# A change to a kernel

A Trainium2 kernel in Tile. Each change is traced through the code before it is run; then its result is given, and at the end why.

## The inputs

From the reference program:

~~~python
D_MODEL = 1024
BATCH = 1
SEQ = 1024
DEPTH = 1
DEC_BATCH = 8
DEC_SEQ = 8
PAST_LEN = 8192
PAGE_SIZE = 128
N_MEM = 256
D_A = 384
D_B = 384
N_XHEADS = 4
XHEAD_DIM = 64
D_X = N_XHEADS * XHEAD_DIM
D_MIX = D_A + D_B + D_X
CONV_A = 3
CONV_B = 31
SPLIT_SIZES = (D_A, D_A, D_A, D_A, D_B, D_B, D_B, D_X, D_X)
D_IN = 4 * D_A + 3 * D_B + 2 * D_X
EPS = 1e-6
kernel_name = "hybrid_shortconv_conformer_memxattn_step"
_first_inputs = setup_inputs
_narrow_inputs = setup_inputs
~~~

The reference program's inputs, by name, type and shape:

~~~text
x_prompt: float32 [1, 1024, 1024]
x_sample: float32 [8, 8, 1024]
state_conv_a: float32 [1, 8, 2, 384]
state_conv_b: float32 [1, 8, 30, 384]
cache_mem_k: float32 [1, 8, 256, 4, 64]
cache_mem_v: float32 [1, 8, 256, 4, 64]
mem_prompt: float32 [1, 256, 1024]
g_norm: float32 [1, 1024]
w_in: float32 [1, 1024, 3200]
w_conv_a: float32 [1, 3, 384]
b_conv_a: float32 [1, 384]
w_conv_b: float32 [1, 31, 384]
b_conv_b: float32 [1, 384]
ln_g: float32 [1, 384]
ln_b: float32 [1, 384]
w_out: float32 [1, 1024, 1024]
g_mem: float32 [1, 1024]
w_mem_k: float32 [1, 1024, 256]
w_mem_v: float32 [1, 1024, 256]
g_final: float32 [1024]
~~~

## The kernel

This version passes the check below. Parts that the changes do not touch are left out, as marked.

~~~python
from collections import deque
from contextlib import ExitStack
import concourse.bass as bass
import concourse.tile as tile
from concourse import mybir
from concourse._compat import with_exitstack
from concourse.masks import make_identity
F32 = mybir.dt.float32
F32R = mybir.dt.float32r
AF = mybir.ActivationFunctionType
ALU = mybir.AluOpType
AX = mybir.AxisListType
D = 1024
KT = 8
SEQ = 1024
NB = 8
NS = 64
NT = SEQ + NS
NMEM = 256
EPS = 1e-6
SCALE = 0.125
NBIG = 45
A0, A1, A2, A3, A4, A5 = 2, 9, 5, 3, 3, 1
S0, S1, S2, S3 = 4, 7, 6, 2
L0, L1, L2 = 1, 3, 2
T1, T2, T3 = 2, 2, 3
TAPPRI = 100
WARM = 8
HEAD = [(0, 256), (256, 256), (512, 256), (768, 320)]
REST = [(0, 384), (384, 384), (768, 320)]
NHEAD = 4
RAW = 512
@with_exitstack
def hybrid_trunk_kernel(
    ctx: ExitStack,
    tc: tile.TileContext,
    x_prompt, x_sample, state_conv_a, state_conv_b, cache_mem_k, cache_mem_v, mem_prompt,
    g_norm, w_in, w_conv_a, b_conv_a, w_conv_b, b_conv_b, ln_g, ln_b, w_out, g_mem,
    w_mem_k, w_mem_v, g_final,
    y_prompt, y_sample, nca_p, ncb_p, nmk, nmv, nca_s, ncb_s,
):
    nc = tc.nc
    S, G, T = nc.scalar, nc.gpsimd, nc.tensor
    last_v = [None]
    class Vector:
        def __getattr__(self, op):
            f = getattr(nc.vector, op)
            def call(*a, **k):
                r = f(*a, **k)
                last_v[0] = r.ins
                return r
            return call
    V = Vector()
    cst = ctx.enter_context(tc.tile_pool(name="cst", bufs=1))
    sml = ctx.enter_context(tc.tile_pool(name="sml", bufs=3))
    big = ctx.enter_context(tc.tile_pool(name="big", bufs=NBIG))
    mmp = ctx.enter_context(tc.tile_pool(name="mmp", bufs=4, space=bass.MemoryType.PSUM))
    sdp = ctx.enter_context(tc.tile_pool(name="sdp", bufs=4, space=bass.MemoryType.PSUM))
    uid = [0]
    def nm(s):
        uid[0] += 1
        return f"{s}_{uid[0]}"
    def B(s, dt=F32, cols=NT):
        return big.tile([128, cols], dt, tag="b", name=nm(s))
    def SD():
        return sdp.tile([128, 512], F32, tag="s", name=nm("sd"))
    def MM():
        return mmp.tile([128, 512], F32, tag="m", name=nm("mm"))
    def SM(s, cols):
        return sml.tile([128, cols], F32, tag=f"{s}{cols}", name=nm(s))
    pe_t, dve_t = [0.0], [0.0]
    steps, taps = deque(), deque()
    def mm(out, lhsT, rhs, start, stop, cost):
        T.matmul(out, lhsT, rhs, start=start, stop=stop)
        pe_t[0] += cost
    def mm3(out, lhs, rhs, n, first, last):
        mm(out, lhs[0], rhs[0], first, last, max(n / 2.4, 107))
    def tr(out, in_, n):
        T.transpose(out, in_, ident[:n, :n])
        pe_t[0] += 107
    def dv(ns):
        dve_t[0] += ns
    def run_taps(n):
        if not taps:
            return
        anchor = last_v[0]
        with tc.issue_after(anchor), tc.high_priority(offset=-TAPPRI):
            for _ in range(min(n, len(taps))):
                taps.popleft()()
    def taps_per(n):
        return 3 if n < NHEAD else T1 if n < 11 else T2 if n < 13 else T3
    def side():
        if steps:
            f = steps.popleft()
            if f is not None:
                f()
    def mk(f, *a):
        return lambda: f(*a)
    def flush_steps():
        while steps:
            side()
    epst = cst.tile([128, 1], F32, name="epst")
    warm = cst.tile([128, 1], F32, name="warm")
    ident = cst.tile([128, 128], F32, name="ident")
    identr = cst.tile([128, 128], F32R, name="identr")
    graw = cst.tile([8, 128], F32, name="graw")
    gT = cst.tile([128, 16], F32, name="gT")
    prm = [cst.tile([128, 54], F32, name=f"prm{j}") for j in range(3)]
    u_s = [cst.tile([128, 334], F32, name=f"us{j}") for j in range(3)]
    s_s = [cst.tile([128, 82], F32, name=f"ss{j}") for j in range(3)]
    qblk = cst.tile([128, 2, NB, 32], F32, name="qblk")
    gf = [None]
    def rstd_chain(ss, n, mean_n, rows=128):
        y = SM("y", n)
        S.activation(y[:rows], ss, AF.Sqrt, bias=epst[:rows], scale=1.0 / mean_n)
        v = SM("v", n)
        V.tensor_scalar(v[:rows], ss, 1.0 / mean_n, EPS, ALU.mult, ALU.add)
        y0 = SM("y0", n)
        V.reciprocal(y0[:rows], y[:rows])
        t = SM("t", n)
        V.tensor_tensor(t[:rows], y0[:rows], v[:rows], ALU.mult)
        t2 = SM("t2", n)
        V.tensor_tensor(t2[:rows], t[:rows], y0[:rows], ALU.mult)
        t3 = SM("t3", n)
        V.tensor_scalar(t3[:rows], t2[:rows], -0.5, 1.5, ALU.mult, ALU.add)
        dv(800)
        return y0, t3
    hh = [None] * KT
    hl = [None] * KT
    xt = [None] * 9
    xrows = [128] * 8 + [64]
    xcols = [i * 128 for i in range(9)]
    groups = [[0, 1], [2, 3], [4, 5], [6, 7, 8]]
    def x_src(i):
        return x_prompt[0, i * 128:(i + 1) * 128, :] if i < 8 else x_sample.rearrange("b t d -> (b t) d")
    def x_load(i):
        xt[i] = xt[i] or B("x", cols=D)
        if xrows[i] < 128:
            G.memset(xt[i][xrows[i]:], 0.0)
        nc.sync.dma_start(xt[i][:xrows[i]], x_src(i))
    class Norm:
        def __init__(self, ts, rows):
            self.ts, self.rows, self.n = ts, rows, len(ts)
            self.ss = SM("ss", self.n)
            if min(rows) < 128:
                G.memset(self.ss, 1.0)
        def square(self, i):
            r = self.rows[i]
            junk = B("junk", cols=D)
            S.activation(junk[:r], self.ts[i][:r], AF.Square, accum_out=self.ss[:r, i:i + 1])
        def square_v(self, i):
            junk = B("junk", cols=D)
            V.tensor_tensor_reduce(
                junk, self.ts[i], self.ts[i], 1.0, 0.0, ALU.mult, ALU.add, self.ss[:, i:i + 1]
            )
            dv(1130)
        def chain(self):
            self.y0, self.t3 = rstd_chain(self.ss, self.n, D)
        def factor(self):
            self.f = SM("f", self.n)
            V.tensor_tensor(self.f, self.y0, self.t3, ALU.mult)
        def scale_act(self, i):
            r, t = self.rows[i], self.ts[i]
            S.activation(t[:r], t[:r], AF.Copy, scale=self.f[:r, i:i + 1])
        def scale(self, i, eng=None):
            r, t = self.rows[i], self.ts[i]
            (eng or V).tensor_scalar(t[:r], t[:r], self.y0[:r, i:i + 1], self.t3[:r, i:i + 1], ALU.mult, ALU.mult)
            if eng is None:
                dv(660)
    def x_half(i, h, q):
        if h == 0:
            xt[i] = B("x", cols=D)
        q.dma_start(xt[i][:, h * 512:h * 512 + 512], x_src(i)[:, h * 512:h * 512 + 512])
    def rescale(k):
        a, b = hh[k][:, :RAW], hl[k][:, :RAW]
        t = B("t", cols=RAW)
        V.tensor_tensor(t, a.bitcast(F32), b.bitcast(F32), ALU.add)
        V.tensor_tensor(t, t, rrow[0][:, RAW:], ALU.mult)
        S.copy(a, t)
        V.tensor_sub(b, t, a.bitcast(F32))
        dv(1900)
    def gm_T():
        ps = SD()
        T.transpose(ps[:, 0:8], graw, ident[:8, :8])
        V.tensor_copy(gT[:, 8:16], ps[:, 0:8])
    def x_T(c, k):
        x_ev(c, k, x_tr(c, k))
    def x_tr(c, k):
        off, n = HEAD[c]
        ps = SD()
        for i in groups[c]:
            o = xcols[i] - off
            tr(ps[:, o:o + 128], xt[i][:, k * 128:(k + 1) * 128], 128)
        return ps
    def x_ev(c, k, ps):
        x_ev_hi(c, k, ps)
        x_ev_lo(c, k, ps)
    def x_ev_hi(c, k, ps):
        off, n = HEAD[c]
        S.activation(hh[k][:, off:off + n], ps[:, :n], AF.Copy, scale=gT[:, k:k + 1])
    def x_ev_lo(c, k, ps):
        off, n = HEAD[c]
        V.scalar_tensor_tensor(
            hl[k][:, off:off + n], ps[:, :n], gT[:, k:k + 1],
            hh[k][:, off:off + n].bitcast(F32), ALU.mult, ALU.subtract,
        )
        dv(n / 0.96 + 130)
# ... lines 208 to 216 left out
    NCT = len(order)
    raw, whi, wlo = {}, {}, {}
    hrw, hwh, hwl = [None] * 4, [None] * 4, [None] * 4
    def hsl(k):
        return slice((k % 2) * 512, (k % 2) * 512 + 512)
    def hw_load(k, q=nc.sync):
        if k % 2 == 0:
            hrw[k // 2] = B("wr", cols=D)
        c0 = order[0][2] * 128
        q.dma_start(hrw[k // 2][:, hsl(k)], w_in[0, k * 128:(k + 1) * 128, c0:c0 + 512])
    def hw_hi(k, copy):
        if k % 2 == 0:
            hwh[k // 2] = B("wh", F32R, D)
            hwl[k // 2] = B("wl", F32R, D)
        c0 = (k % 2) * 512
        for a in (range(c0, c0 + 512, 256) if k == 0 else ()):
            copy(hwh[0][:, a:a + 256], hrw[0][:, a:a + 256])
        if k:
            copy(hwh[k // 2][:, hsl(k)], hrw[k // 2][:, hsl(k)])
    def hw_lo(k):
        V.tensor_sub(hwl[k // 2][:, hsl(k)], hrw[k // 2][:, hsl(k)], hwh[k // 2][:, hsl(k)].bitcast(F32))
        dv(602)
    def w_block(n, k, lo):
        if n < NHEAD:
            o = (k % 2) * 512 + n * 128
            return (hwl if lo else hwh)[k // 2][:, o:o + 128]
        return (wlo if lo else whi)[n][:, k * 128:(k + 1) * 128]
    def w_load(n):
        if n >= NCT:
            return
        c0 = order[n][2] * 128
        raw[n] = B("wr", cols=D)
        nc.sync.dma_start(
            raw[n].rearrange("p (k c) -> p k c", k=KT),
            w_in[0, :, c0:c0 + 128].rearrange("(k p) c -> p k c", p=128),
        )
    def split(dst_hi, dst_lo, src, a, b):
        S.copy(dst_hi[:, a:b], src[:, a:b])
        V.tensor_sub(dst_lo[:, a:b], src[:, a:b], dst_hi[:, a:b].bitcast(F32))
        dv((b - a) / 0.96 + 69)
    def w_hi(n, copy):
        whi[n] = B("wh", F32R, D)
        wlo[n] = B("wl", F32R, D)
        for a in (0, 512):
            copy(whi[n][:, a:a + 512], raw[n][:, a:a + 512])
    def w_lo(n):
        for a in (0, 512):
            V.tensor_sub(wlo[n][:, a:a + 512], raw[n][:, a:a + 512], whi[n][:, a:a + 512].bitcast(F32))
            dv(602)
    def w_split(n, half):
        if n >= NCT:
            return
        if half == 0:
            whi[n] = B("wh", F32R, D)
            wlo[n] = B("wl", F32R, D)
        split(whi[n], wlo[n], raw[n], half * 512, half * 512 + 512)
# ... lines 273 to 275 left out
    def tb(ap):
        return ap.rearrange("p (b t) -> p t b", b=NB)
    def queue_taps(j):
        w = prm[j][:, W31:W31 + 31]
        def tap(k):
            if k == 0:
                accB[j] = B("accB")
            acc = accB[j][:, :SEQ]
            src = u_p[j][:, k:k + SEQ]
            if k == 0:
                V.tensor_scalar(acc, src, w[:, 0:1], prm[j][:, BB:BB + 1], ALU.mult, ALU.add)
            else:
                V.scalar_tensor_tensor(acc, src, w[:, k:k + 1], acc, ALU.mult, ALU.add)
            dv(1200)
        reds = []
        def products(k0, nk):
            pr = B("prod", cols=D)
            p3 = pr[:, :nk * NS].rearrange("p (k i) -> p k i", i=NS)
            for k in range(nk):
                src = u_s[j][:, (k0 + k) * NB:(k0 + k) * NB + NS]
                S.activation(p3[:, k, :], src, AF.Copy, scale=w[:, k0 + k:k0 + k + 1])
            r = sml.tile([128, NS], F32, tag="red", name=nm("red"), bufs=2)
            V.reduce_sum(r, pr[:, :nk * NS].rearrange("p (k i) -> p i k", i=NS), axis=AX.X)
            dv(1000)
            reds.append(r)
        def total():
            V.scalar_tensor_tensor(
                tb(accB[j][:, SEQ:]), reds[0].rearrange("p (t b) -> p t b", b=NB), prm[j][:, BB:BB + 1],
                reds[1].rearrange("p (t b) -> p t b", b=NB), ALU.add, ALU.add,
            )
            dv(200)
        for k in range(31):
            taps.append(mk(tap, k))
            if k == 10:
                taps.append(mk(products, 0, 16))
            if k == 20:
                taps.append(mk(products, 16, 15))
        taps.append(total)
    sig = [None] * 3
    s_p = [None] * 3
    cgt = [None]
    tA = [None] * 3
    Q = [None] * 4
    aO = [None] * 2
    mh, ml = [None] * KT, [None] * KT
    ms = [None]
    def chunks(n):
        return HEAD if n < NHEAD else REST
    def pieces(ch):
        off, n = ch
        np_ = min(off + n, SEQ) - off
        return off, n, np_, n - np_
    rawc, rrow = [False], [None]
    def take(dst, ps, off, n):
        if rawc[0]:
            V.tensor_tensor(dst, ps[:, :n], rrow[0][:, RAW + off:RAW + off + n], ALU.mult)
            dv(n / 0.96 + 70)
        else:
            S.copy(dst, ps[:, :n])
    def us_new(j):
        return u_s[j][:, 240:304].rearrange("p (t b) -> p t b", b=NB)
    def ev_a(c, ps, j):
        off, n, p, s = pieces(c)
        if c[0] == 0:
            u_p[j] = B("u")
            G.memset(u_p[j][:, 0:30], 0.0)
        take(u_p[j][:, 30 + off:30 + off + p], ps, off, p)
        if s:
            S.copy(us_new(j), tb(ps[:, p:n]))
    def ev_g(c, ps, j):
        off, n, p, s = pieces(c)
        if c[0] == 0:
            sig[j] = B("sig")
        if j == 0:
            take(sig[j][:, off:off + n], ps, off, n)
            if s:
                S.activation(sig[0], sig[0], AF.Sigmoid)
                V.tensor_tensor(u_p[0][:, 30:30 + SEQ], u_p[0][:, 30:30 + SEQ], sig[0][:, :SEQ], ALU.mult)
                dv(1140)
        else:
            S.activation(sig[j][:, off:off + n], ps[:, :n], AF.Sigmoid)
            u = u_p[j][:, 30 + off:30 + off + p]
# ... lines 358 to 362 left out
            dv(250)
            queue_taps(j)
    def ev_q(c, ps, j):
        off, n, p, s = pieces(c)
        if c[0] == 0:
            for i in range(2):
                Q[2 * j + i] = B("Q", F32R, SEQ)
        qs = [(Q[2 * j + i], slice(64 * i, 64 * i + 64), slice(64 - 64 * i, 128 - 64 * i)) for i in range(2)]
        for i, (q, a, b) in enumerate(qs):
            S.copy(q[a, off:off + p], ps[a, :p])
            if s:
                h = 2 * j + i
                S.copy(qblk[a, j, :, h * 8:h * 8 + 8], ps[a, p:n].rearrange("p (b t) -> p b t", b=NB))
        for q, a, b in qs:
            V.tensor_sub(q[b, off:off + p], ps[a, :p], q[a, off:off + p].bitcast(F32))
            dv(p / 0.96 + 70)
    def ev_cg(c, ps, j):
        off, n, _, _ = pieces(c)
        if c[0] == 0:
            cgt[0] = B("cg")
        take(cgt[0][:, off:off + n], ps, off, n)
    def ev_v(c, ps, j):
        off, n, p, s = pieces(c)
        if c[0] == 0:
            s_p[j] = B("s")
            G.memset(s_p[j][:, 0:2], 0.0)
        V.tensor_tensor(s_p[j][:, 2 + off:2 + off + p], ps[:, :p], cgt[0][:, off:off + p], ALU.mult)
        dv(p / 0.96 + 70)
        if s:
            V.tensor_tensor(
                s_s[j][:, 16:80].rearrange("p (t b) -> p t b", b=NB),
                tb(ps[:, p:n]), tb(cgt[0][:, SEQ:NT]), ALU.mult,
            )
            V.tensor_copy(s_s[j][:, 80:82], s_p[j][:, SEQ:SEQ + 2])
            conv_a(j)
    def conv_a(j):
        if True:
# ... lines 400 to 403 left out
            def ssl(k):
                return s_s[j][:, k * NB:k * NB + NS].rearrange("p (t b) -> p t b", b=NB)
            V.tensor_scalar(o, s_p[j][:, 0:SEQ], ws[0], b, ALU.mult, ALU.add)
            V.tensor_scalar(os_, ssl(0), ws[0], b, ALU.mult, ALU.add)
            for k in (1, 2):
                V.scalar_tensor_tensor(o, s_p[j][:, k:k + SEQ], ws[k], o, ALU.mult, ALU.add)
                V.scalar_tensor_tensor(os_, ssl(k), ws[k], os_, ALU.mult, ALU.add)
            dv(4000)
    def ev_bg(c, ps, j):
        off, n, _, _ = pieces(c)
        V.tensor_tensor(tA[j][:, off:off + n], ps[:, :n], tA[j][:, off:off + n], ALU.mult)
        dv(n / 0.96 + 70)
    sz = [None]
    def ev_z(c, ps, kk, src):
        off, n, p, s = pieces(c)
        if c[0] == 0:
            sz[0] = B("sz")
            mh[kk] = B("mh", F32R, SEQ)
            ml[kk] = B("ml", F32R, SEQ)
        m = src[:, off:off + n]
        S.activation(sz[0][:, off:off + n], ps[:, :n], AF.Silu)
        V.tensor_tensor(m, sz[0][:, off:off + n], m, ALU.mult)
# ... lines 426 to 434 left out
    def evac(n, c, ps):
        kind, j, _ = order[n]
        c = chunks(n)[c]
        rawc[0] = n < NHEAD and c[0] < RAW
        if kind == "zA":
            ev_z(c, ps, j, tA[j])
        elif kind == "zB":
            ev_z(c, ps, 3 + j, accB[j])
        elif kind == "zX":
            ev_z(c, ps, 6 + j, aO[j])
        else:
            {"g": ev_g, "a": ev_a, "q": ev_q, "cg": ev_cg, "v": ev_v, "bg": ev_bg}[kind](c, ps, j)
    def pass_k(n, c, ps, p, k, last=2):
        off, N = chunks(n)[c]
        h = hl if p == 2 else hh
        mm(
            ps[:, :N], w_block(n, k, p == 1), h[k][:, off:off + N],
            p == 0 and k == 0, p == last and k == KT - 1, N / 2.4,
        )
    def pass_(n, c, ps, p):
        for k in range(KT):
            pass_k(n, c, ps, p, k)
            if k in (3, 7):
                side()
    def proj(n, c):
        ps = MM()
        for p in range(3):
            pass_(n, c, ps, p)
        evac(n, c, ps)
        run_taps(taps_per(n))
    stb = [None] * 2
    prw = [None]
    def load_params():
# ... lines 468 to 481 left out
        G.memset(qblk, 0.0)
    def params_T(j):
        ps = SD()
        cs = slice(j * 128, j * 128 + 128)
# ... lines 486 to 501 left out
    wm = {}
    kv = [None]
    kvv = [None]
    KH, KL = [None], [None]
    def mem_load():
        for i in range(2):
            mt[i] = B("mem", cols=D)
            nc.sync.dma_start(mt[i], mem_prompt[0, i * 128:(i + 1) * 128, :])
    def mem_norm():
        n = Norm(mt, [128, 128])
        for i in range(2):
            n.square(i)
        n.chain()
        for i in range(2):
            n.scale(i)
    def mem_T(k2):
        if k2 == 0:
            for s in ("h0", "h1", "l0", "l1"):
                mT[s] = B("mT", F32R, D)
        ps = SD()
        for a in range(2):
            k = 2 * k2 + a
            for i in range(2):
                tr(ps[:, a * 256 + i * 128:a * 256 + i * 128 + 128], mt[i][:, k * 128:(k + 1) * 128], 128)
        for a in range(2):
            k = 2 * k2 + a
            hi = mT[f"h{k // 4}"][:, (k % 4) * 256:(k % 4) * 256 + 256]
            lo = mT[f"l{k // 4}"][:, (k % 4) * 256:(k % 4) * 256 + 256]
            p = ps[:, a * 256:a * 256 + 256]
            S.activation(hi, p, AF.Copy, scale=gT[:, 8 + k:9 + k])
            V.scalar_tensor_tensor(lo, p, gT[:, 8 + k:9 + k], hi.bitcast(F32), ALU.mult, ALU.subtract)
            dv(400)
    def wm_load(q):
        wm["r", q] = B("wmr", cols=D)
        r = wm["r", q].rearrange("p (a c) -> p a c", a=2)
        nc.sync.dma_start(r[:, :, 0:256], w_mem_k[0, q * 256:q * 256 + 256, :].rearrange("(a p) c -> p a c", p=128))
        nc.sync.dma_start(r[:, :, 256:512], w_mem_v[0, q * 256:q * 256 + 256, :].rearrange("(a p) c -> p a c", p=128))
    def wm_split(q, half):
        if half == 0:
            wm["h", q] = B("wmh", F32R, D)
            wm["l", q] = B("wml", F32R, D)
        split(wm["h", q], wm["l", q], wm["r", q], half * 512, half * 512 + 512)
    kvps = [None] * 2
    def kv_mm(q, i):
        if q == 0:
            kvps[i] = SD()
        for a in range(2):
            k = 2 * q + a
            for wk, hk in (("h", "h"), ("l", "h"), ("h", "l")):
                mm(
                    kvps[i], mT[f"{hk}{k // 4}"][:, (k % 4) * 256 + i * 128:(k % 4) * 256 + i * 128 + 128],
                    wm[wk, q][:, a * 512:a * 512 + 512],
                    k == 0 and wk == "h" and hk == "h", k == KT - 1 and hk == "l", 216,
                )
    def kv_ev(i):
        if i == 0:
            kv[0] = B("kv", cols=D)
            kvv[0] = B("kd", cols=D)
        S.copy(kv[0][:, i * 512:i * 512 + 512], kvps[i])
        for r in range(2):
            V.tensor_copy(
                kvv[0][:, i * 512:i * 512 + 512].rearrange("p (h r d) -> p h r d", h=4, r=2)[:, :, r, :],
                kvps[i][:, 0:256].rearrange("p (h d) -> p h d", h=4),
            )
        dv(700)
        nc.sync.dma_start(nmk[0, 0, i * 128:i * 128 + 128].rearrange("m h d -> m (h d)"), kv[0][:, i * 512:i * 512 + 256])
        nc.sync.dma_start(nmv[0, 0, i * 128:i * 128 + 128].rearrange("m h d -> m (h d)"), kv[0][:, i * 512 + 256:i * 512 + 512])
    def k_T(hp):
        if hp == 0:
            KH[0] = B("KH", F32R, D)
            KL[0] = B("KL", F32R, D)
        ps = SD()
        for a in range(2):
            for i in range(2):
                h = 2 * hp + a
                tr(ps[:, a * 256 + i * 128:a * 256 + i * 128 + 128], kvv[0][:, i * 512 + h * 128:i * 512 + h * 128 + 128], 128)
        sl = slice(hp * 512, hp * 512 + 512)
        S.copy(KH[0][:, sl], ps)
        V.tensor_sub(KL[0][:, sl], ps, KH[0][:, sl].bitcast(F32))
        dv(600)
    P_, PT, mx_, sm_ = {}, {}, {}, {}
    def at_scores(i):
        if i == 0:
            for p in range(2):
                aO[p] = B("aO")
        tk = slice(i * 128, i * 128 + 128)
        P_[i] = B("P", cols=D)
        mx = SM("mx", 4)
        nb = SM("nb", 4)
        sm_[i] = SM("sm", 4)
        bank = []
        for hp in range(2):
            ps = SD()
            bank.append(ps)
            for a in range(2):
                h = 2 * hp + a
                for n, kk in enumerate((KH[0], KL[0])):
                    mm(ps[:, a * 256:a * 256 + 256], Q[h][:, tk], kk[:, h * 256:h * 256 + 256], n == 0, n == 1, 109)
            V.reduce_max(mx[:, 2 * hp:2 * hp + 2], ps.rearrange("p (a b) -> p a b", a=2), axis=AX.X)
        V.tensor_scalar(nb, mx, -SCALE, None, ALU.mult)
        dv(1300)
        for h in range(4):
            S.activation(
                P_[i][:, h * 256:h * 256 + 256], bank[h // 2][:, (h % 2) * 256:(h % 2) * 256 + 256],
                AF.Exp, bias=nb[:, h:h + 1], scale=SCALE, accum_out=sm_[i][:, h:h + 1],
            )
    def at_norm(i):
        rc = SM("rc", 4)
        V.reciprocal(rc, sm_[i])
        dv(100)
        for h in range(4):
            p = P_[i][:, h * 256:h * 256 + 256]
            S.activation(p, p, AF.Copy, scale=rc[:, h:h + 1])
    def at_T(i):
        PT[i] = B("PT", cols=D)
        for q in range(2):
            ps = SD()
            for a in range(4):
                c = (q * 4 + a) * 128
                tr(ps[:, a * 128:a * 128 + 128], P_[i][:, c:c + 128], 128)
            S.copy(PT[i][:, q * 512:q * 512 + 512], ps)
    def at_pv(i):
        banks = [SD(), SD()]
        for hp in range(2):
            for t in range(4):
                for m in range(2):
                    for a in range(2):
                        h = 2 * hp + a
                        mm(
                            banks[hp][a * 64:a * 64 + 64, t * 128:t * 128 + 128],
                            kv[0][:, m * 512 + 256 + h * 64:m * 512 + 256 + h * 64 + 64],
                            PT[i + t][:, (h * 2 + m) * 128:(h * 2 + m) * 128 + 128],
                            m == 0, m == 1, 57,
                        )
        for hp in range(2):
            S.copy(aO[hp][:, i * 128:i * 128 + 512], banks[hp])
    kc, vc, KTs, Os, Pts = {}, {}, {}, {}, {}
    def c_load(g, p):
        b0 = g * 4 + 2 * p
        for d, src in ((kc, cache_mem_k), (vc, cache_mem_v)):
            d[g, p] = B("cache", cols=D)
            for i in range(2):
                nc.sync.dma_start(
                    d[g, p][:, i * 512:i * 512 + 512].rearrange("p (m c) -> p m c", m=2),
                    src[0, b0 + i].rearrange("(m p) h d -> p m (h d)", p=128),
                )
    def sa_T(g, bp, p):
        if bp == 0:
            KTs[g, p] = B("KTs", cols=D)
        ps = SD()
        for i in range(2):
            for m in range(2):
                c = (i * 2 + m)
                tr(ps[:, c * 128:c * 128 + 128], kc[g, bp][:, c * 256 + p * 128:c * 256 + p * 128 + 128], 128)
        o = KTs[g, p][:, bp * 512:bp * 512 + 512]
        S.copy(o, ps)
    def sa_scores():
        banks = [SD(), SD()]
        for g in range(2):
            for p in range(2):
                for b in range(4):
                    mm(
                        banks[g][b * 32:b * 32 + 32, 0:256], qblk[:, p, g * 4 + b, :],
                        KTs[g, p][:, b * 256:b * 256 + 256], p == 0, p == 1, 55,
                    )
        for g in range(2):
            ps = banks[g]
            mx, nb = SM("mx", 1), SM("nb", 1)
            P_["s", g] = B("Ps", cols=256)
            sm_["s", g] = SM("sm", 1)
            V.reduce_max(mx, ps[:, 0:256], axis=AX.X)
            V.tensor_scalar(nb, mx, -SCALE, None, ALU.mult)
            S.activation(P_["s", g], ps[:, 0:256], AF.Exp, bias=nb, scale=SCALE, accum_out=sm_["s", g])
            dv(500)
    def sa_norm(g):
        rc = SM("rc", 1)
        V.reciprocal(rc, sm_["s", g])
        V.tensor_scalar(P_["s", g], P_["s", g], rc, None, ALU.mult)
        dv(400)
    def sa_pT(g):
        ps = SD()
        for m in range(2):
            tr(ps[:, m * 128:m * 128 + 128], P_["s", g][:, m * 128:m * 128 + 128], 128)
        Pts[g] = B("Pts", cols=256)
        V.tensor_copy(Pts[g], ps[:, 0:256])
        dv(330)
    def sa_pv():
        banks = [SD(), SD()]
        for g in range(2):
            for m in range(2):
                for b in range(4):
                    mm(
                        banks[g][b * 32:b * 32 + 32, 0:256],
                        Pts[g][:, m * 128 + b * 32:m * 128 + b * 32 + 32],
                        vc[g, b // 2][:, (b % 2) * 512 + m * 256:(b % 2) * 512 + m * 256 + 256],
                        m == 0, m == 1, 55,
                    )
        for g in range(2):
            Os[g] = B("Os", cols=256)
            S.copy(Os[g], banks[g][:, 0:256])
    def sa_out(g):
        ps = SD()
        for p in range(2):
            tr(ps[:, p * 128:p * 128 + 128], Os[g][:, p * 128:p * 128 + 128], 128)
        for p in range(2):
            for i in range(2):
                h = 2 * p + i
                r = slice(i * 64, i * 64 + 64)
                V.tensor_copy(
                    aO[p][r, SEQ + g * 32:SEQ + g * 32 + 32].rearrange("p (b t) -> p b t", b=4),
# ... lines 712 to 714 left out
    def st_out():
        tb_ = B("ncb", cols=384)
        ta = B("nca", cols=384)
        ps = SD()
        for j in range(3):
            T.transpose(ps[:, j * 128:j * 128 + 128], u_s[j][:, 206:334], ident)
        pe_t[0] += 321
        S.copy(tb_, ps[:, :384])
        ps = SD()
# ... lines 724 to 744 left out
        ps = SD()
# ... lines 746 to 752 left out
    def ln_mean():
        lst["nmu"] = SM("lnnmu", 9)
        V.tensor_scalar(lst["nmu"], lst["sum"], -1.0 / 384, None, ALU.mult)
        dv(100)
    def ln_sq(i):
        t = lnx[i // 2][:, (i % 2) * 384:(i % 2) * 384 + 384]
        junk = SD()
        S.activation(junk[:, :384], t, AF.Square, bias=lst["nmu"][:, i:i + 1], accum_out=lst["sq"][:, i:i + 1])
    def ln_rstd():
        y0, t3 = rstd_chain(lst["sq"], 9, 384)
        lst["r"] = SM("lnr", 9)
        V.tensor_tensor(lst["r"], y0, t3, ALU.mult)
    def ln_scale(i):
        t = lnx[i // 2][:, (i % 2) * 384:(i % 2) * 384 + 384]
        V.tensor_scalar(t, t, lst["nmu"][:, i:i + 1], lst["r"][:, i:i + 1], ALU.add, ALU.mult)
        dv(330)
    def ln_out(j, g):
        ps = SD()
        for n, i in enumerate(((0, 1, 2, 3), (4, 5, 6, 7), (8,))[g]):
            o = (i % 2) * 384 + j * 128
            tr(ps[:, n * 128:n * 128 + 128], lnx[i // 2][:, o:o + 128], 128)
        src = ps if g < 2 else ps[:, 64:128]
        n = 512 if g < 2 else NS
        S.activation(
            accB[j][:, g * 512:g * 512 + n], src, AF.Silu,
            bias=prm[j][:, LB:LB + 1], scale=prm[j][:, LG:LG + 1],
        )
    worder = [0, 1, 2, 6, 7, 3, 4, 5]
    wo_r, wo_h, wo_l = {}, {}, {}
    def wo_load(k):
        wo_r[k] = B("wor", cols=D)
        nc.sync.dma_start(wo_r[k], w_out[0, k * 128:(k + 1) * 128, :])
    def wo_split(k, half):
        if half == 0:
            wo_h[k] = B("woh", F32R, D)
            wo_l[k] = B("wol", F32R, D)
        split(wo_h[k], wo_l[k], wo_r[k], half * 512, half * 512 + 512)
    def out_tile(i, hook=None):
# ... lines 791 to 793 left out
        banks = [MM(), MM()]
# ... lines 795 to 815 left out
        s1 = SM("os1", 1)
        V.tensor_tensor(s1[:rows], ss[:rows, 0:1], ss[:rows, 1:2], ALU.add)
        y0, t3 = rstd_chain(s1[:rows], 1, D, rows)
        dst = y_sample.rearrange("b t d -> (b t) d") if sample else y_prompt[0, i * 128:i * 128 + 128, :]
        r = SM("r", 1)
        V.tensor_tensor(r[:rows], y0[:rows], t3[:rows], ALU.mult)
        V.scalar_tensor_tensor(xr[:rows], xr[:rows], r[:rows], gf[0][:rows, :D], ALU.mult, ALU.mult)
        nc.sync.dma_start(dst, xr[:rows])
    def out_mm(bank, i, n, k, cs, last):
        w = cs.stop - cs.start
        a, b = mh[k][:, i * 128:i * 128 + 128], ml[k][:, i * 128:i * 128 + 128]
        mm(bank[:, :w], a, wo_h[k][:, cs], n == 0, False, w / 2.4)
        mm(bank[:, :w], b, wo_h[k][:, cs], False, False, w / 2.4)
        mm(bank[:, :w], a, wo_l[k][:, cs], False, last, w / 2.4)
    def out_last(i):
# ... lines 831 to 833 left out
        pre = SM("opre", 1)
        parts = [slice(0, 512), slice(512, 768), slice(768, 1024)]
        rh, rl = B("rh", F32R, 256), B("rl", F32R, 256)
        S.copy(identr, ident)
        split(rh, rl, xr[:, parts[2]], 0, 256)
        for f, cs in enumerate(parts):
            w = cs.stop - cs.start
            bank = MM()
            if f == 2:
                mm(bank[:, :w], identr, rh, True, False, w / 2.4)
                mm(bank[:, :w], identr, rl, False, False, w / 2.4)
            for n, k in enumerate(worder):
                out_mm(bank, i, n + (f == 2), k, cs, n == KT - 1)
            res = bank[:, :w] if f == 2 else xr[:, cs]
            if f < 2:
                V.tensor_tensor(res, bank[:, :w], res, ALU.add)
            junk = SD()
            S.activation(junk[:, :w], res, AF.Square, accum_out=ss[:, f:f + 1])
            if f == 1:
                V.tensor_tensor(pre, ss[:, 0:1], ss[:, 1:2], ALU.add)
                V.tensor_scalar(pre, pre, 1.0 / D, EPS, ALU.mult, ALU.add)
            V.scalar_tensor_tensor(yg[:, cs], res, -0.5, gf[0][:, cs], ALU.mult, ALU.mult)
        y, v, y0, t, r = (SM(n, 1) for n in ("y", "v", "y0", "t", "t3"))
        S.activation(y, ss[:, 2:3], AF.Sqrt, bias=pre, scale=1.0 / D)
        V.scalar_tensor_tensor(v, ss[:, 2:3], 1.0 / D, pre, ALU.mult, ALU.add)
        V.reciprocal(y0, y)
        V.scalar_tensor_tensor(t, y0, v, y0, ALU.mult, ALU.mult)
        V.scalar_tensor_tensor(r, t, -3.0, y0, ALU.add, ALU.mult)
        dst = y_prompt[0, i * 128:i * 128 + 128]
        for cs in (slice(0, 320), slice(320, 640)):
            V.tensor_scalar(yg[:, cs], yg[:, cs], r, None, ALU.mult)
            nc.sync.dma_start(dst[:, cs], yg[:, cs])
        cs = slice(640, 1024)
        S.activation(yg[:, cs], yg[:, cs], AF.Copy, scale=r)
        nc.scalar.dma_start(dst[:, cs], yg[:, cs])
    xres = {}
    def xres_load(i):
        xres[i] = B("xres", cols=D)
        nc.sync.dma_start(xres[i][:xrows[i]], x_src(i))
    def startup():
        V.memset(epst, EPS)
        make_identity(nc, ident)
        x_half(0, 0, nc.sync)
        nc.scalar.dma_start(graw, g_norm[0].rearrange("(k p) -> k p", p=128))
# ... lines 878 to 880 left out
        S.activation(warm, epst, AF.Sqrt)
        hw_load(2)
        for i in (0, 1):
            x_half(i, 1, nc.sync)
        for k in (3, 4, 5):
            hw_load(k)
        x_load(2)
        for k in (6, 7):
            hw_load(k)
        for i in range(3, 8):
            x_load(i)
        for k in range(KT):
            hh[k] = B("hh", F32R)
            hl[k] = B("hl", F32R)
        wps = MM()
        for _ in range(WARM):
            T.matmul(wps[:, :128], ident, ident, start=True, stop=True)
        xt[8] = B("x", cols=D)
        n0, n1, n2, n3 = (Norm([xt[i] for i in g], [xrows[i] for i in g]) for g in groups)
        rrow[0] = B("rrow", cols=2 * RAW)
        def r_bc(norm, off):
            norm.chain()
            norm.factor()
            for i in (0, 1):
                o = off + i * 128
                V.tensor_scalar(rrow[0][:, o:o + 128], ident, 0.0, norm.f[:, i:i + 1], ALU.mult, ALU.add)
            dv(500)
        def r_tr(off):
            ps = SD()
            for i in (0, 1):
                o = off + i * 128
                tr(ps[:, i * 128:i * 128 + 128], rrow[0][:, o:o + 128], 128)
            return ps
        banks = [SD() for _ in range(4)]
        def x0_tr(k, i):
            tr(banks[k][:, i * 128:i * 128 + 128], xt[i][:, k * 128:(k + 1) * 128], 128)
        T.transpose(wps[:, 256:264], graw, ident[:8, :8])
        V.tensor_copy(gT[:, 0:8], wps[:, 256:264])
        for k in range(3):
            for i in (0, 1):
                x0_tr(k, i)
        acc = [MM() for _ in range(NHEAD)]
        def p(k, j):
            for n in range(NHEAD):
                pass_k(n, 0, acc[n], j, k, 1)
        def hi(k):
            x_ev_hi(0, k, banks[k])
        def lo(k):
            x_ev_lo(0, k, banks[k])
        def late(k):
            banks.append(SD())
            for i in (0, 1):
                x0_tr(k, i)
# ... lines 934 to 958 left out
        nc.sync.dma_start(graw, g_mem[0].rearrange("(k p) -> k p", p=128))
        w_load(NHEAD)
        late(4)
        late(5)
# ... lines 963 to 981 left out
        p(3, 1)
        n0.square(0)
        hw_hi(5, S.copy)
        hw_lo(5)
        p(4, 0)
        n0.square(1)
        p(4, 2)
        p(4, 1)
        hw_hi(6, S.copy)
        hw_lo(6)
        p(5, 0)
        hw_hi(7, S.copy)
        r_bc(n0, 0)
        hw_lo(7)
        p(5, 2)
        p(5, 1)
        t1 = [x_tr(1, 0), x_tr(1, 1)]
        p(6, 0)
        x_ev(1, 0, t1[0])
        x_ev(1, 1, t1[1])
        p(6, 2)
        p(6, 1)
        rps = r_tr(0)
        S.copy(rrow[0][:, RAW:RAW + 256], rps[:, :256])
        t1.append(x_tr(1, 2))
        x_ev_hi(1, 2, t1[2])
        for n in range(NHEAD):
            for j in (0, 2, 1):
                pass_k(n, 0, acc[n], j, KT - 1, 1)
            if n == 0:
                t1.append(x_tr(1, 3))
                x_ev_hi(1, 3, t1[3])
                n1.square(0)
            evac(n, 0, acc[n])
        x_ev_lo(1, 2, t1[2])
        x_ev_lo(1, 3, t1[3])
        acc = [MM() for _ in range(NHEAD)]
        for k in range(KT):
            if k > 3:
                x_ev(1, k, t1[k])
            for n in range(NHEAD):
                pass_k(n, 1, acc[n], 0, k)
            if k + 4 < KT:
                t1.append(x_tr(1, k + 4))
            if k == 4:
                n1.square(1)
        r_bc(n1, 256)
        n2.square(0)
        n2.square(1)
        n2.chain()
        n3.square(0)
        n2.factor()
        n2.scale_act(0)
        n2.scale(1)
        n3.square(1)
        n3.square(2)
        for n in range(NHEAD):
            pass_(n, 1, acc[n], 1)
        rps = r_tr(256)
        V.tensor_copy(rrow[0][:, RAW + 256:], rps[:, :256])
        steps.extend([None, None])
        for k in range(KT):
            steps.append(mk(x_T, 2, k))
        for n in range(NHEAD):
            pass_(n, 1, acc[n], 2)
            evac(n, 1, acc[n])
        flush_steps()
        n3.chain()
        n3.scale(0)
        n3.scale(1)
        n3.scale(2)
    if True:
        with tc.manual_schedule():
            startup()
        for k in range(KT):
            steps.append(mk(x_T, 3, k))
        for k in range(KT):
            steps += [mk(rescale, k), None]
        for n in range(NHEAD):
            proj(n, 2)
        w_load(NHEAD + 1)
        for h in range(2):
            steps.append(mk(w_split, NHEAD, h))
        steps.append(mem_norm)
        for j in range(3):
            steps += [mk(params_T, j), None]
        steps.append(gm_T)
        for n in (0, 3, 1, 2):
            proj(n, 3)
        flush_steps()
        for n in range(NHEAD, NCT):
            w_load(n + 2)
            kind, j, _ = order[n]
            if n == NHEAD:
                for q in range(2):
                    wm_load(q)
                for k in range(4):
                    steps += [mk(mem_T, k), None, None]
                for q in range(4):
                    for h in range(2):
                        steps += [mk(wm_split, q, h), None]
                    steps += [None] * 4
                    for i in range(2):
                        steps += [mk(kv_mm, q, i), None, None]
                    if q < 2:
                        steps.append(mk(wm_load, q + 2))
                steps += [mk(kv_ev, 0), mk(kv_ev, 1)] + [None] * 6 + [mk(k_T, 0), mk(k_T, 1)]
            if n == 10:
                flush_steps()
            if n == 11:
                c_load(0, 0)
                NO = [None]
                steps += NO * A0
                steps += [mk(at_scores, 0)] + NO * A1 + [mk(at_norm, 0)] + NO * A2
                for i in range(8):
                    nxt = i < 7
                    steps += ([mk(at_scores, i + 1)] if nxt else []) + NO * A3
                    steps += [mk(at_T, i)] + NO * A4
                    steps += ([mk(at_norm, i + 1)] if nxt else []) + ([mk(at_pv, i - 3)] if i % 4 == 3 else []) + NO * A5
            if n == 12:
                c_load(0, 1)
            if n == 13:
                c_load(1, 0)
            if n == 14:
                c_load(1, 1)
                for g in range(2):
                    for bp in range(2):
                        for p in range(2):
                            steps.append(mk(sa_T, g, bp, p))
                            steps.append(None)
                steps.append(sa_scores)
                steps += [None] * S0
                for g in range(2):
                    steps.append(mk(sa_norm, g))
                steps += [None] * S1
                for g in range(2):
                    steps.append(mk(sa_pT, g))
                steps += [None] * S2
                steps.append(sa_pv)
                steps += [None] * S3
                for g in range(2):
                    steps.append(mk(sa_out, g))
            if n == 17:
                ms[0] = B("ms", F32R, D)
                steps.append(st_out)
            if n == 19:
                run_taps(1000)
                for i in range(9):
                    steps += [mk(ln_in, i), None]
                steps += [ln_mean, None]
                for i in range(9):
                    steps += [mk(ln_sq, i)]
                steps += [None] * L0 + [ln_rstd] + [None] * L1
                for g in range(3):
                    for i in ((0, 1, 2, 3), (4, 5, 6, 7), (8,))[g]:
                        steps.append(mk(ln_scale, i))
                    for j in range(3):
                        steps += [None] * L2 + [mk(ln_out, j, g)]
            if n == 22:
                flush_steps()
                gf[0] = B("gf", cols=D)
                nc.sync.dma_start(gf[0], g_final.partition_broadcast(128))
                wo_load(worder[0])
                wo_load(worder[1])
                xres_load(0)
            if n == 23:
                for k in (0, 1):
                    steps += [None, mk(wo_split, worder[k], 0), None, mk(wo_split, worder[k], 1)]
                wo_load(worder[2])
            for c in range(3):
                proj(n, c)
                if c < 2:
                    w_split(n + 1, c)
        flush_steps()
        def hook(n):
            for m in ((2, 3) if n == 0 else (n + 3,)):
                if m < KT:
                    if worder[m] not in wo_r:
                        wo_load(worder[m])
                    wo_split(worder[m], 0)
                    wo_split(worder[m], 1)
        for m in range(3, 6):
            wo_load(worder[m])
        xres_load(1)
        seq = [0, 8, 1, 2, 3, 4, 5, 6, 7]
        xres_load(8)
        for n, i in enumerate(seq):
            if n + 2 < 9 and seq[n + 2] not in xres:
                xres_load(seq[n + 2])
            if n == 8:
                out_last(i)
            else:
                out_tile(i, hook if n == 0 else None)
_INS = [
    "x_prompt", "x_sample", "state_conv_a", "state_conv_b", "cache_mem_k", "cache_mem_v", "mem_prompt",
# ... lines 1177 to 1179 left out
_OUTS = [
# ... lines 1181 to 1184 left out
def kernel(**inputs):
# ... lines 1186 to 1192 left out
    for name in _INS:
        a = _np.ascontiguousarray(inputs[name])
        arrays[f"in_{name}_dram"] = a
        args.append(nc.dram_tensor(f"in_{name}_dram", a.shape, _mybir.dt.from_np(a.dtype), kind="ExternalInput").ap())
    for i, (shape, dtype) in enumerate(_OUTS):
        dt = _mybir.dt.from_np(_np.dtype(dtype))
        args.append(nc.dram_tensor(f"out_{i}_dram", shape, dt, kind="ExternalOutput").ap())
# ... lines 1200 to 1204 left out
~~~

## The check

Each version is built for the chip and then run in the instruction-level simulator with its race detector on. The run must end, and the outputs must be finite and agree with the reference within bounds. A version can fail by a data race, a semaphore race, a deadlock, NaN or inf, wrong values, a read of memory that it has not written, or a refusal by the build. The simulator fills memory that was never written with NaN and refuses most reads of bytes that still belong to an earlier tile. Tile gives a tile its slot at its first write; tiles of one tag take their slots in the order in which the code first writes them, while other ready work may be reordered; a deadlock over slots is found when the kernel is built. The race detector takes semaphore waits and drains, with what follows from them, as order. Queue order serves between TensorE's matmuls and transposes, except in the row-tile case below; on another engine it does not order a compute instruction's write after an earlier compute instruction's read, whatever the distance. It also counts as data races, when nothing orders them, two engines on one PSUM bank and 32-partition quadrant, reads included; two matmuls from different row tiles of one tiling mode into one bank and quadrant; and two Pool instructions in which different Q7 cores both read or both write the same 16 partitions, the cores being counted from each operand's start partition. A wait on an engine's compute instruction covers its earlier compute instructions. Most reads of SBUF or PSUM bytes last written under another tensor's name are refused, padding included.

## Change 1, to the kernel above

~~~diff
--- before.py
+++ after.py
@@ -579,7 +579,7 @@
         S.copy(KH[0][:, sl], ps)
         V.tensor_sub(KL[0][:, sl], ps, KH[0][:, sl].bitcast(F32))
         dv(600)
-    P_, PT, mx_, sm_ = {}, {}, {}, {}
+    P_, PT, mx_, sm_, kvs = {}, {}, {}, {}, {}
     def at_scores(i):
         if i == 0:
             for p in range(2):
@@ -613,25 +613,42 @@
             p = P_[i][:, h * 256:h * 256 + 256]
             S.activation(p, p, AF.Copy, scale=rc[:, h:h + 1])
     def at_T(i):
-        PT[i] = B("PT", cols=D)
+        if i % 4 == 0:
+            for s in "hl":
+                for q in range(4):
+                    PT[s, q] = B("PT", F32R, D)
+        if i == 0:
+            for s in "hl":
+                kvs[s] = B("kvs", F32R, D)
+            v = kv[0].rearrange("p (m c) -> p m c", m=2)[:, :, 256:512]
+            h, l = (kvs[s][:, :512].rearrange("p (m c) -> p m c", m=2) for s in "hl")
+            S.copy(h, v)
+            V.tensor_sub(l, v, h.bitcast(F32))
+            dv(600)
         for q in range(2):
             ps = SD()
             for a in range(4):
                 c = (q * 4 + a) * 128
                 tr(ps[:, a * 128:a * 128 + 128], P_[i][:, c:c + 128], 128)
-            S.copy(PT[i][:, q * 512:q * 512 + 512], ps)
+            for a in range(2):
+                src = ps[:, a * 256:a * 256 + 256].rearrange("p (c t) -> p c t", c=2)
+                tk = slice((i % 4) * 128, (i % 4) * 128 + 128)
+                h, l = (PT[s, q * 2 + a].rearrange("p (c t) -> p c t", c=2)[:, :, tk] for s in "hl")
+                S.copy(h, src)
+                V.tensor_sub(l, src, h.bitcast(F32))
+                dv(390)
     def at_pv(i):
         banks = [SD(), SD()]
         for hp in range(2):
-            for t in range(4):
-                for m in range(2):
+            for m in range(2):
+                for n, (vs, s) in enumerate(("hh", "lh", "hl")):
                     for a in range(2):
                         h = 2 * hp + a
                         mm(
-                            banks[hp][a * 64:a * 64 + 64, t * 128:t * 128 + 128],
-                            kv[0][:, m * 512 + 256 + h * 64:m * 512 + 256 + h * 64 + 64],
-                            PT[i + t][:, (h * 2 + m) * 128:(h * 2 + m) * 128 + 128],
-                            m == 0, m == 1, 57,
+                            banks[hp][a * 64:a * 64 + 64],
+                            kvs[vs][:, m * 256 + h * 64:m * 256 + h * 64 + 64],
+                            PT[s, h][:, m * 512:m * 512 + 512],
+                            m == 0 and n == 0, m == 1 and n == 2, 110,
                         )
         for hp in range(2):
             S.copy(aO[hp][:, i * 128:i * 128 + 512], banks[hp])
~~~

### Trace

1. Hunks in order.
 - Line 582: adds an empty dict `kvs`.
 - `at_T`: `PT[i]` (one F32 tile per token block) becomes eight F32R tiles `PT["h"|"l", 0..3]` per group of four blocks, tag "b". At `i == 0` two F32R tiles `kvs["h"|"l"]` are added. Each transposed bank is split into high and low parts by `S.copy` and `V.tensor_sub`.
 - `at_pv`: the matmuls change from F32, 128 columns wide, to F32R, 512 columns wide, with three products (hh, lh, hl). The output is `banks[hp][a * 64:a * 64 + 64]`, in two `SD()` banks. The closing copies into `aO` are unchanged.

2. The dict and its keys. `for s in "hl"` gives keys ("h",0) to ("l",3). `enumerate(("hh", "lh", "hl"))` unpacks each two-letter string into `vs, s`, so the products are vh·Ph, vl·Ph and vh·Pl. Only the low-by-low term is dropped, as elsewhere in the kernel. The local `h, l` in `at_T` are views, and `h` in `at_pv` is a separate integer. No name clashes.

3. Is the layout of `kvs` right? `kv[0]` has 1024 columns: 512 per memory half m, with V at 256:512. The view `[:, :, 256:512]` is [128, 2, 256], and the target `kvs[s][:, :512]` viewed with m=2 is also [128, 2, 256]. Head h at half m then sits at m*256 + h*64. `at_pv` reads `m * 256 + h * 64`, 64 wide. First: m=0, h=0 reads 0:64. Last: m=1, h=3 reads 448:512. Columns 512:1024 are never written and never read. This closes.

4. Is the layout of `PT` right? The old chunk index was h*2+m, and transposes fill bank q with chunks 4q to 4q+3. The new `src` for a=0 in q=0 is chunks 0 and 1, which is head 0 with m=0,1, going to `PT[s, 0]`. For q=1, a=1 it is chunks 6 and 7, head 3, going to `PT[s, 3]`. View c=2 puts m at m*512, and `tk` covers (i%4)*128. With i=0 this is 0:128, i=2 gives 256:384, and i=7 gives 384:512. `at_pv` reads `m * 512:m * 512 + 512`, so all four blocks must be written.
 - i=3: `at_T(3)` is queued before `at_pv(0)`, and i=7 before `at_pv(4)`, so all four are written.
 - i=4 replaces the dict entries, but `at_pv(0)` was queued in trip i=3, before `at_T(4)`. It read the old tiles. This closes.

5. Are the split operands legal? `S.copy(h, src)` reads PSUM and writes SBUF. `V.tensor_sub(l, src, h.bitcast(F32))` has one PSUM input and one SBUF input, which is allowed. For `kvs` both inputs are in SBUF and start at partition 0. Could the a=1 `S.copy` collide with the a=0 `V.tensor_sub` on the same bank? Both engines read one PSUM tile, and the framework serialises same-bank accesses of two engines within a tensor. This closes.

6. Accumulation flags in `at_pv`. For hp=0 the order is m=0: hh(a=0), hh(a=1), lh, lh, hl, hl, then m=1 likewise. Start is set at m=0, n=0 once per a. The a=0 start writes partitions 0:64 (quadrants 0 and 1), and a=1 writes 64:128 (quadrants 2 and 3). The Trainium skill's PSUM page says a start clears the bank only in the quadrants written, so a=1 does not clear a=0. Each output is 512 fp32, exactly one bank. Stop falls on m=1, n=2. The values are right if the instructions exist in this form.

7. Do those instructions exist in this form? The old `at_pv` used F32 for both operands, with output start 0 or 64. Now `kvs[vs]` and `PT[s, h]` are F32R, and for a=1 the output is `banks[hp][64:128]` with a 64-column stationary operand.
 - Which printed float32r matmuls exist elsewhere? `pass_k` writes `ps[:, :N]`, `at_scores` writes `ps[:, a * 256:...]`, `kv_mm` writes `kvps[i]`, and `out_last` writes `bank[:, :w]`, directly and through `out_mm`. All start at partition 0, with 128 stationary columns.
 - The matmuls with column offsets are `sa_scores` (`b * 32`) and `sa_pv` (`b * 32`), whose operands `qblk`, `KTs`, `Pts` and `vc` are all F32.
 - The Trainium skill's PSUM page states that float32r matmuls force col_grp=0xf, the mask of all four column strips. Its TensorE page states that the output's start partition selects the column tile, and that a tile position differing from it is refused.

 For a=1 the output asks for column tile 64, strips 2 and 3, while the dtype forces all four strips, which only fits a tile starting at column 0. The two requirements conflict. The first such instruction is hp=0, m=0, n=0, a=1 of `at_pv(0)`. The a=0 output starts at 0 and has no such conflict. This points to a refusal as the instruction is built or checked, though the skill does not print a rule naming float32r with a nonzero output partition.

8. Slots of tag "b". Before, a group held up to four PT tiles; now it holds eight from its first `at_T`, plus two `kvs` tiles. `kv[0]` is last read at `i == 0`, so it is released earlier. The net growth is about five slots of 45. Long-lived neighbours are 16 of `hh`/`hl`, four `Q`, `KH`/`KL`, up to eight cache tiles, the accumulators and the weight tiles. `order` and the allocation in `conv_a` are left out, so the total cannot be formed.
 - Can the first group drain? Its eight tiles wait only on `at_pv(0)`'s matmuls, which need two `sdp` banks and no "b" slot.
 - In the second group the P tiles and `aO` also live beside eight cache tiles that only the later `sa_*` steps release. A slot cycle there is possible and stays open. It would be found by the scheduler, after the instruction itself has been created.

9. Bytes and banks. Tag "b" keeps its slot size: 1024 F32R columns are 4096 bytes, below the 4352 of NT columns. SBUF does not grow. The `SD()` count per call is unchanged.

10. Ranking. Indexing, flags, names and ordering close. The first fault to be met is the float32r matmul into partitions 64:128, which is independent of schedule. Behind it stands a possible slot deadlock from the extra tiles. The forecast is a refusal by the build at `at_pv`'s a=1 matmul.

Verdict before the run: the build refuses it (chance of passing: 20 in 100).

### Result

The version deadlocked.

~~~text
DeadlockException: Deadlock detected!
Tile wl_295_2138 (needed by I-2140, InstTensorTensor from kernel.py::49) is waiting for a slot of tag 'b' of pool 'big' (bufs=45); all of that tag's slots are held by KH_228_1602, KL_229_1603, PT_281_2098, PT_282_2099, PT_283_2100, PT_284_2101, PT_285_2102, PT_286_2103, PT_287_2104, PT_288_2105, Q_235_1702, Q_236_1703, Q_243_1807, Q_244_1808, accB_162_937, accB_224_1591, cache_252_1905, cache_253_1908, cache_272_2050, cache_273_2053, hh_13_125, hh_15_127, hh_17_129, hh_19_131, hh_21_133, hh_23_135, hh_25_137, hh_27_139, hl_14_126, hl_16_128, hl_18_130, hl_20_132, hl_22_134, hl_24_136, hl_26_13 [cut]
If the tiles on a line above must be live at the same time, raise bufs= for their tag or give some of them another tag.
  line 1217, in kernel: with _tile.TileContext(nc) as tc:
~~~

## Trying a fix

`w_split` needs a slot for `wl_295`, and all 45 of tag 'b' are held. The list, cut after `hl_26`, shows `PT_281` to `PT_288`: one group's eight tiles. Step 8 let that group drain, but its last reader is `at_pv(0)`, queued at `i == 3`. Before it come `at_scores(2)` and `at_scores(3)`, whose `P` tiles need slots requested after `wl_295`. `at_T(0)` now first writes eight `PT` and two `kvs` tiles; formerly it wrote one `PT` tile, and four accumulated by `i == 3`. The line `for q in range(4)` under `for s in "hl"` set this off. Four `PT` tiles and one V tile must suffice. Groups of two blocks need 8 x 256 columns per part, so two tiles each. Both V parts fill one tile exactly.

~~~diff
--- before.py
+++ after.py
@@ -614,11 +614,12 @@
             S.activation(p, p, AF.Copy, scale=rc[:, h:h + 1])
     def at_T(i):
-        if i % 4 == 0:
+        if i % 2 == 0:
             for s in "hl":
-                for q in range(4):
+                for q in range(2):
                     PT[s, q] = B("PT", F32R, D)
         if i == 0:
-            for s in "hl":
-                kvs[s] = B("kvs", F32R, D)
+            kvt = B("kvs", F32R, D)
+            for n, s in enumerate("hl"):
+                kvs[s] = kvt[:, n * 512:n * 512 + 512]
             v = kv[0].rearrange("p (m c) -> p m c", m=2)[:, :, 256:512]
             h, l = (kvs[s][:, :512].rearrange("p (m c) -> p m c", m=2) for s in "hl")
@@ -631,11 +632,10 @@
                 c = (q * 4 + a) * 128
                 tr(ps[:, a * 128:a * 128 + 128], P_[i][:, c:c + 128], 128)
-            for a in range(2):
-                src = ps[:, a * 256:a * 256 + 256].rearrange("p (c t) -> p c t", c=2)
-                tk = slice((i % 4) * 128, (i % 4) * 128 + 128)
-                h, l = (PT[s, q * 2 + a].rearrange("p (c t) -> p c t", c=2)[:, :, tk] for s in "hl")
-                S.copy(h, src)
-                V.tensor_sub(l, src, h.bitcast(F32))
-                dv(390)
+            src = ps.rearrange("p (c t) -> p c t", c=4)
+            tk = slice((i % 2) * 128, (i % 2) * 128 + 128)
+            h, l = (PT[s, q].rearrange("p (c t) -> p c t", c=4)[:, :, tk] for s in "hl")
+            S.copy(h, src)
+            V.tensor_sub(l, src, h.bitcast(F32))
+            dv(600)
     def at_pv(i):
         banks = [SD(), SD()]
@@ -646,11 +646,11 @@
                         h = 2 * hp + a
                         mm(
-                            banks[hp][a * 64:a * 64 + 64],
+                            banks[hp][a * 64:a * 64 + 64, 0:256],
                             kvs[vs][:, m * 256 + h * 64:m * 256 + h * 64 + 64],
-                            PT[s, h][:, m * 512:m * 512 + 512],
+                            PT[s, hp][:, (a * 2 + m) * 256:(a * 2 + m) * 256 + 256],
                             m == 0 and n == 0, m == 1 and n == 2, 110,
                         )
         for hp in range(2):
-            S.copy(aO[hp][:, i * 128:i * 128 + 512], banks[hp])
+            S.copy(aO[hp][:, i * 128:i * 128 + 256], banks[hp][:, 0:256])
     kc, vc, KTs, Os, Pts = {}, {}, {}, {}, {}
     def c_load(g, p):
@@ -1115,5 +1115,5 @@
                     steps += ([mk(at_scores, i + 1)] if nxt else []) + NO * A3
                     steps += [mk(at_T, i)] + NO * A4
-                    steps += ([mk(at_norm, i + 1)] if nxt else []) + ([mk(at_pv, i - 3)] if i % 4 == 3 else []) + NO * A5
+                    steps += ([mk(at_norm, i + 1)] if nxt else []) + ([mk(at_pv, i - 1)] if i % 2 == 1 else []) + NO * A5
             if n == 12:
                 c_load(0, 1)
~~~

A group now holds four `PT` tiles plus one `kvs`, five in place of ten. That equals the passing kernel's four `PT` plus `kv` at `i == 3`, and `at_pv(0)` drains the first group at `i == 1`. The two `aO` tiles are first written earlier, and left-out lines hide the total, so a slot shortage at `n == 12` remains possible. The deadlock may also have hidden a refusal of the float32r matmul into partitions 64:128, the larger risk. Chance of passing: 56 in 100.

The patched version was refused by the build.

~~~text
DOES NOT COMPILE: (Matmult: I-2266)Source Kernel "kernel:"File "kernel.py",line 74 [INTERNAL_ERROR] [NCC_IXCG864] ISA check failed
 6# 0x000055B130BD759B in bin/walrus_driver
[cut]
~~~

### A second try, on top of the first

The slot fault is gone: scheduling finished, and a fault that the first one hid now shows, the one step 7 forecast. The ISA check refuses Matmult I-2266. The message names neither operands nor reason, and it is cut. I-2266 is likely in `at_pv(0)`, whose matmuls are the kernel's only float32r ones with 64 stationary columns, and for `a == 1` with an output starting at partition 64. By the Trainium skill's page "PSUM — Partial Sum Buffer", float32r forces all four column strips, which cannot fit there. One repair is 128 stationary columns and output partition 0. V columns `m * 256 + hp * 128` already hold both heads; run against both heads' P, they fill 128 x 512, whose diagonal blocks are wanted. Contiguous moving columns need each bank's transposes in the order m, then head.

~~~diff
--- before.py
+++ after.py
@@ -630,5 +630,5 @@
             ps = SD()
             for a in range(4):
-                c = (q * 4 + a) * 128
+                c = (q * 4 + (a % 2) * 2 + a // 2) * 128
                 tr(ps[:, a * 128:a * 128 + 128], P_[i][:, c:c + 128], 128)
             src = ps.rearrange("p (c t) -> p c t", c=4)
@@ -643,14 +643,14 @@
             for m in range(2):
                 for n, (vs, s) in enumerate(("hh", "lh", "hl")):
-                    for a in range(2):
-                        h = 2 * hp + a
-                        mm(
-                            banks[hp][a * 64:a * 64 + 64, 0:256],
-                            kvs[vs][:, m * 256 + h * 64:m * 256 + h * 64 + 64],
-                            PT[s, hp][:, (a * 2 + m) * 256:(a * 2 + m) * 256 + 256],
-                            m == 0 and n == 0, m == 1 and n == 2, 110,
-                        )
+                    mm(
+                        banks[hp],
+                        kvs[vs][:, m * 256 + hp * 128:m * 256 + hp * 128 + 128],
+                        PT[s, hp][:, m * 512:m * 512 + 512],
+                        m == 0 and n == 0, m == 1 and n == 2, 216,
+                    )
         for hp in range(2):
-            S.copy(aO[hp][:, i * 128:i * 128 + 256], banks[hp][:, 0:256])
+            for a in range(2):
+                r = slice(a * 64, a * 64 + 64)
+                S.copy(aO[hp][r, i * 128:i * 128 + 256], banks[hp][r, a * 256:a * 256 + 256])
     kc, vc, KTs, Os, Pts = {}, {}, {}, {}, {}
     def c_load(g, p):
~~~

Each matmul now has the form of `kv_mm`: float32r, 128 stationary columns, 512 moving columns, output from partition 0 over one bank. One accumulation group fills each bank, so no start clears another's bits. The off-diagonal blocks are finite and never copied. Slot and bank counts stay as in the patched version that scheduled. Two narrower copies per bank replace one, which may shift the schedule slightly. The remaining risk is that I-2266 was another instruction. Chance of passing: 87 in 100.

The patched version passed the check.

The run confirms that the slots suffice and that the reshaped float32r matmuls pass build and simulation; the patched version was not run on a chip. It does not show whether the `a == 0` form alone would have been refused. The patch cures both faults for the check. It gives up four-block groups, and half of each product is discarded. "need each bank's transposes" is false: permuted views in the evacuation could give the same layout.

## Why change 1 failed

The check's description decides the first fault: tiles of one tag get their slots at first write, in code order, so later `P` tiles cannot pass a waiting weight tile. One `PT` tile per block protected the old lines. The second fault's likely rule is the Trainium skill's: float32r takes all four column strips, and the output's start partition picks the column tile. By that reading, F32 operands protected the old 64-column matmuls.

On a chip. The build stops while the instructions are being ordered, so no program exists and nothing reaches a chip.

The trace in hindsight. Step 8 went wrong. It held that the first group's eight tiles "wait only on `at_pv(0)`'s matmuls, which need two `sdp` banks and no "b" slot". Those matmuls need all four blocks. Its growth of "about five" fits the group's end; at block 0 it is ten new tiles against one, with at most `kv[0]` given back. It put the risk in the second group, where all eight cache tiles would have been loaded; the stall came in the first group, with four held.

A partial tally was possible: 16 `hh`/`hl`, 4 `Q`, 2 `KH`/`KL`, 8 PT, 2 `kvs`, 4 cache and about 5 weight tiles make 41 of 45, before P tiles, accumulators and gates.

Step 10 ranked the refusal that step 7 forecast first. The order was wrong, since the slot scheduling comes before the ISA check, but the refusal was real: it appeared as soon as the slots sufficed. That float32r matmuls with 128 stationary columns and output from partition 0 then passed supports step 7's reading, though the message gives no reason and the run does not separate `a == 0` from `a == 1`.

To carry over. When a change allocates a whole group's tiles at its first block, count the tag's slots at that block and check whether the step that frees them needs tiles of the same tag first written later in code than other waiting ones. A deadlock found at scheduling can hide a later refusal, so when a change makes a matmul float32r, check its stationary columns and output start partition as well.
